# A change to a kernel

A Trainium2 kernel in Tile for eight cores. Each change is traced through the code before it is run; then its result is given, and at the end why.

## The inputs

From the reference program:

~~~python
D_MODEL = 1024
BATCH = 1
SEQ = 512
DEPTH = 1
CHUNK = 64
HEAD_DIM = 64
Q_BLOCK = 128
A_HEADS = 4
A_QK = A_HEADS * 2 * HEAD_DIM
A_WIDTH = A_HEADS * 2 * HEAD_DIM
B_HEADS = 8
B_KV_HEADS = 2
B_WINDOW_CHUNKS = 2
B_WIDTH = B_HEADS * HEAD_DIM
B_KV = B_KV_HEADS * HEAD_DIM
C_HEADS = 8
C_LEFT_CHUNKS = 8
C_WIDTH = C_HEADS * HEAD_DIM
C_MAX_REL = 256
C_REL_SIZE = C_MAX_REL + CHUNK
T5_BUCKETS = 32
T5_MAX_DIST = 128
D_FF = 2816
CONV_W = 3
N_BRANCHES = 3
EPS = 1e-6
NEG_INF = -1e30
IN_SIZES = [A_QK, A_QK, A_WIDTH, B_WIDTH, B_KV, B_KV, C_WIDTH, C_WIDTH, C_WIDTH]
IN_COLS = sum(IN_SIZES)
SPLIT_POINTS = [int(v) for v in np.cumsum(IN_SIZES)[:-1]]
kernel_name = "hybrid_gated_streaming_encoder"
_drawn_inputs = setup_float32
def setup_float32(seed: int = 0) -> dict:
    key = jax.random.key(0)
    ks = jax.random.split(key, 24)
    def nrm(k, shape, scale):
        return jax.random.normal(k, shape, jnp.float32) * scale
    return {
        'x': nrm(ks[0], (BATCH, SEQ, D_MODEL), 1.0),
        'w_in': nrm(ks[1], (DEPTH, D_MODEL, IN_COLS), D_MODEL ** -0.5),
        'lambda_q1': nrm(ks[2], (DEPTH, HEAD_DIM), 0.1),
        'lambda_k1': nrm(ks[3], (DEPTH, HEAD_DIM), 0.1),
        'lambda_q2': nrm(ks[4], (DEPTH, HEAD_DIM), 0.1),
        'lambda_k2': nrm(ks[5], (DEPTH, HEAD_DIM), 0.1),
        'subln_g': 1.0 + nrm(ks[6], (DEPTH, 2 * HEAD_DIM), 0.02),
        't5_table': nrm(ks[7], (T5_BUCKETS, A_HEADS + B_HEADS), 0.5),
        'sinks': nrm(ks[8], (DEPTH, B_HEADS), 0.5),
        'c_rel_table': nrm(ks[9], (DEPTH, C_REL_SIZE, C_HEADS), 0.5),
        'w_proj_a': nrm(ks[10], (DEPTH, A_WIDTH, D_MODEL), A_WIDTH ** -0.5),
        'w_proj_b': nrm(ks[11], (DEPTH, B_WIDTH, D_MODEL), B_WIDTH ** -0.5),
        'w_proj_c': nrm(ks[12], (DEPTH, C_WIDTH, D_MODEL), C_WIDTH ** -0.5),
        'w_gate': nrm(ks[13], (DEPTH, D_MODEL, N_BRANCHES * D_MODEL), D_MODEL ** -0.5),
        'b_gate': nrm(ks[14], (DEPTH, N_BRANCHES * D_MODEL), 0.1),
        'w_out': nrm(ks[15], (DEPTH, D_MODEL, D_MODEL), D_MODEL ** -0.5),
        'g_pre_mix': 1.0 + nrm(ks[16], (DEPTH, D_MODEL), 0.02),
        'g_post_mix': 1.0 + nrm(ks[17], (DEPTH, D_MODEL), 0.02),
        'g_pre_ffn': 1.0 + nrm(ks[18], (DEPTH, D_MODEL), 0.02),
        'g_post_ffn': 1.0 + nrm(ks[19], (DEPTH, D_MODEL), 0.02),
        'w_ffn_up': nrm(ks[20], (DEPTH, D_MODEL, 2 * D_FF), D_MODEL ** -0.5),
        'conv_w': nrm(ks[21], (DEPTH, CONV_W, 2 * D_FF), CONV_W ** -0.5),
        'conv_b': nrm(ks[22], (DEPTH, 2 * D_FF), 0.02),
        'w_ffn_down': nrm(ks[23], (DEPTH, D_FF, D_MODEL), D_FF ** -0.5),
    }
def setup_float32(seed=0):
    import zlib
    import numpy as np
    out = dict(_drawn_inputs(seed))
    spreads = {}
    factors = {'subln_g': 3.289,
     'sinks': 64.0,
     'g_post_mix': 3.477,
     'g_pre_ffn': 3.493,
     'g_post_ffn': 17.39,
     'conv_b': 3.564}
    for name, (base, spread) in spreads.items():
        noise = np.random.default_rng([zlib.crc32(name.encode()), seed]).standard_normal(out[name].shape)
        drawn = base * np.exp(spread * noise) if base else spread * noise
        out[name] = __import__('jax').numpy.asarray(drawn.astype(out[name].dtype))
    for name, factor in factors.items():
        out[name] = (out[name] * factor).astype(out[name].dtype)
    return out
def setup_inputs():
    return {k: jnp.asarray(v).astype(jnp.bfloat16) for k, v in setup_float32(0).items()}
~~~

## The kernel

This version passes the check below.

~~~python
import numpy as np
import ml_dtypes
import concourse.bass as bass
from concourse import mybir
BF = mybir.dt.bfloat16
F32 = mybir.dt.float32
AF = mybir.ActivationFunctionType
OP = mybir.AluOpType
GROUPS = [list(range(8))]
NEG = -1e30
def input_shard_spec():
    return {"w_ffn_down": (None, ("core_a", "core_b", "hbm"), None)}
def _consts():
    ident = np.eye(128, dtype=np.float32)
    anti = ident[::-1].copy()
    p = np.arange(128)
    quarter = (p[:, None] % 32 == p[None, :] % 32).astype(np.float32) / 1024.0
    mats = np.concatenate([ident, anti, quarter], axis=1).astype(ml_dtypes.bfloat16)
    rel = np.arange(640) - 511
    n = np.abs(rel)
    large = 8 + sum((n >= b).astype(np.int64) for b in (12, 16, 23, 32, 46, 64, 91))
    bucket = np.where(rel > 0, 16, 0) + np.where(n < 8, n, large)
    onehot = (np.arange(32)[:, None] == bucket[None, :]).astype(np.float32)
    table = np.zeros((2, 64, 1792), dtype=np.float32)
    table[0, :32, 0:640] = onehot
    table[0, :32, 640:1024] = onehot[:, 256:640]
    table[1, :32, 1408:1792] = onehot[:, 256:640]
    table[1, :, 1024:1088] = np.eye(64)
    table[1, 0, 1088:1343] = 1.0
    table[1, 63, 1343:1408] = 1.0
    onehot = table.reshape(2, 64 * 1792).astype(ml_dtypes.bfloat16)
    sel = np.zeros((8, 4, 128), dtype=np.float32)
    sel[:4, 0, :] = 1.0
    sel[4:, 0, :64] = 1.0
    sel[:4, 1, :] = -1.0
    sel[4:, 1, 64:] = 1.0
    sel[:4, 2, :] = 1.0
    sel[4:, 3, :] = 1.0
    expand = np.zeros((12, 3, 128), dtype=np.float32)
    for g in range(3):
        for q in range(4):
            expand[4 * g + q, g, 32 * q : 32 * q + 32] = 1.0
    return mats, onehot, expand.reshape(12, 384).astype(ml_dtypes.bfloat16), sel.reshape(8, 512).astype(ml_dtypes.bfloat16)
def kernel(tc, ins, outs):
    nc = tc.nc
    mats_np, onehot_np, expand_np, sel_np = _consts()
    expand_d = nc.inline_tensor(expand_np, name="c_expand")
    mats_d = nc.inline_tensor(mats_np, name="c_mats")
    onehot_d = nc.inline_tensor(onehot_np, name="c_onehot")
    sel_d = nc.inline_tensor(sel_np, name="c_sel")
    ps = nc.sync.partition_id()
    pg = nc.gpsimd.partition_id()
    pa = nc.scalar.partition_id()
    w_in, w_gate = ins["w_in"][0], ins["w_gate"][0]
    x, out = ins["x"][0], outs[0][0]
    with (
        tc.sbuf_pool(name="keep", bufs=1) as kp,
        tc.sbuf_pool(name="work", bufs=2) as wp,
        tc.psum_pool(name="banks", bufs=8) as pp,
    ):
        def keep(name, shape, dt=BF, tag=None):
            return kp.tile(shape, dt, name=name, tag=tag or name)
        def bank():
            return pp.tile([128, 512], F32, name="bank", tag="bank")
        def tbank():
            return pp.tile([128, 1024], BF, name="tbank", tag="bank")
        xt = [keep(f"xt{h}", [128, 2, 1024], tag=f"xd{h}") for h in range(2)]
        mats = keep("mats", [128, 384])
        ident, anti, quart_b = mats[:, 0:128], mats[:, 128:256], mats[:, 256:384]
        rows = keep("rows", [4, 128])
        grow1 = keep("grow1", [1, 1024], tag="wg")
        grow_b = keep("grow_b", [128, 1024], tag="wu")
        ones = keep("ones", [1, 128])
        xn = [keep(f"xn{h}", [32, 1024]) for h in range(2)]
        crows = keep("crows", [24, 128])
        warm = keep("warm", [128, 512])
        t5 = keep("t5", [32, 9])
        btab = keep("btab", [64, 1792])
        crel = keep("crel", [64, 5, 2])
        sel = keep("sel", [128, 4, 128])
        lamr = keep("lamr", [128, 4, 64])
        sink_b = keep("sink_b", [128, 1])
        base = ps * 128 + (ps // 4) * 1792
        wq = keep("wq", [128, 8, 128])
        wk = keep("wk", [128, 8, 128])
        wqkb = keep("wqkb", [128, 8, 128])
        wv = keep("wv", [128, 8, 192])
        wg = keep("wg", [128, 8, 3, 128])
        wpa = keep("wpa", [128, 4, 128])
        wpc = keep("wpc", [128, 4, 128])
        wpb = keep("wpb", [64, 8, 128])
        cw = ins["conv_w"][0]
        cb = ins["conv_b"][0:1, :]
        wo = keep("wo", [128, 8, 1024])
        expand = keep("expand", [12, 3, 128])
        grow_in = keep("grow_in", [12, 256])
        xr = [keep(f"xr{h}", [128, 256]) for h in range(2)]
        wu = keep("wu", [128, 8, 704])
        wd = keep("wd", [128, 3, 1024])
        def conv_loads():
            for g in range(2):
                s0 = ps * 352 + 2816 * g
                r0 = 12 * g
                for j in range(3):
                    nc.sync.dma_start(
                        crows[r0 + 2 * j : r0 + 2 * j + 2, :],
                        cw[j, bass.ds(s0, 256)].rearrange("(m c) -> m c", c=128),
                    )
                nc.sync.dma_start(crows[r0 + 6 : r0 + 9, 0:96], cw[:, bass.ds(s0 + 256, 96)])
                nc.sync.dma_start(
                    crows[r0 + 9 : r0 + 11, :], cb[0, bass.ds(s0, 256)].rearrange("(m c) -> m c", c=128)
                )
                nc.sync.dma_start(crows[r0 + 11 : r0 + 12, 0:96], cb[:, bass.ds(s0 + 256, 96)])
        def load_cols(dst, src, start, n):
            nc.sync.dma_start(dst, src[:, bass.ds(start, n)].rearrange("(k p) c -> p k c", p=128))
        def first_loads():
            nc.vector.memset(warm[:], 0.0)
            nc.vector.memset(ones[:], 1.0)
            nc.vector.memset(crows[:], 0.0)
            nc.gpsimd.memset(nhalf[:], -0.5)
            for a in range(2):
                nc.sync.dma_start(xt[0][:, a, :], x[128 * a : 128 * a + 128, :])
            nc.scalar.dma_start(grow1[:], ins["g_pre_mix"][:, :])
            nc.scalar.dma_start(mats[:], mats_d[:, :])
            nc.scalar.dma_start(
                btab[:], onehot_d[bass.ds(pa // 4, 1), :].rearrange("o (p c) -> (o p) c", p=64)
            )
            nc.gpsimd.dma_start(
                crel[:], ins["c_rel_table"][0][:, bass.ds(pg % 4 * 2, 2)].rearrange("(j p) h -> p j h", p=64)
            )
            nc.gpsimd.dma_start(t5[:], ins["t5_table"][:, bass.ds(pg % 4, 9)])
            load_cols(wq[:], w_in, base, 128)
            load_cols(wk[:], w_in, base + 512, 128)
            nc.sync.dma_start(xt[1][:], x[256:512, :].rearrange("(a p) d -> p a d", p=128))
        def qkb_loads():
            load_cols(wqkb[:, :, 0:64], w_in, ps * 64 + 1536, 64)
            load_cols(wqkb[:, :, 64:128], w_in, (ps // 4) * 64 + 2048, 64)
        def sel_loads():
            nc.gpsimd.dma_start(sel[:], sel_d[bass.ds(pg, 1), :].to_broadcast([128, 512]))
            nc.gpsimd.dma_start(sink_b[:], ins["sinks"][0:1, bass.ds(pg, 1)].to_broadcast([128, 1]))
        def lam_loads():
            for j, nm in enumerate(("lambda_q1", "lambda_k1", "lambda_q2", "lambda_k2")):
                nc.gpsimd.dma_start(lamr[:, j, :], ins[nm][0:1, :].to_broadcast([128, 64]))
        def row_loads():
            nc.gpsimd.dma_start(
                rows[0:3, :], ins["b_gate"][0].rearrange("(b c) -> b c", c=1024)[:, bass.ds(pg * 128, 128)]
            )
            nc.gpsimd.dma_start(rows[3:4, :], ins["subln_g"][:, :])
        def second_loads():
            load_cols(wv[:, :, 0:128], w_in, base + 1024, 128)
            load_cols(wv[:, :, 128:192], w_in, (ps // 4) * 64 + 2176, 64)
            for b in range(3):
                load_cols(wg[:, :, b, :], w_gate, ps * 128 + 1024 * b, 128)
            for dst, nm, rowp in ((wpb, "w_proj_b", 64), (wpa, "w_proj_a", 128), (wpc, "w_proj_c", 128)):
                nc.sync.dma_start(
                    dst[:], ins[nm][0][:, bass.ds(ps * 128, 128)].rearrange("(k p) c -> p k c", p=rowp)
                )
            nc.sync.dma_start(expand[:], expand_d[:, :].rearrange("r (g p) -> r g p", g=3))
            for j, nm in enumerate(("g_post_mix", "g_pre_ffn", "g_post_ffn")):
                nc.sync.dma_start(grow_in[4 * j : 4 * j + 4, :], ins[nm][0].rearrange("(q c) -> q c", c=256))
            nc.sync.dma_start(wo[:], ins["w_out"][0].rearrange("(k p) c -> p k c", p=128))
            conv_loads()
            for h in range(2):
                xsrc = x[bass.ds(ps * 16 + 256 * h, 16), :]
                nc.sync.dma_start(
                    xn[h][:],
                    bass.AP(xsrc.tensor, xsrc.offset, [[128 * 1024, 2], [1024, 16], [1, 1024]]),
                )
            for g in range(2):
                load_cols(wu[:, :, 352 * g : 352 * g + 352], ins["w_ffn_up"][0], ps * 352 + 2816 * g, 352)
        def wd_loads():
            nc.gpsimd.dma_start(wd[:, 0:2, :], ins["w_ffn_down"][0][0:256, :].rearrange("(m p) c -> p m c", p=128))
            nc.gpsimd.dma_start(wd[0:96, 2, :], ins["w_ffn_down"][0][256:352, :])
        grow = {nm: keep("row_" + nm, [128, 256]) for nm in ("g_post_mix", "g_pre_ffn", "g_post_ffn")}
        def expand_rows():
            for j, nm in enumerate(("g_post_mix", "g_pre_ffn", "g_post_ffn")):
                pb = bank()
                nc.tensor.matmul(pb[:, 0:256], expand[:, j, :], grow_in[:], start=True, stop=True)
                nc.scalar.activation(grow[nm][:], pb[:, 0:256], AF.Copy, scale=0.5 if j == 0 else 1.0)
        yac = [keep(f"yac{h}", [128, 8, 256]) for h in range(2)]
        ybr = [keep(f"ybr{h}", [64, 8, 256]) for h in range(2)]
        mixr = [keep(f"mixr{h}", [128, 8, 32]) for h in range(2)]
        u2r = [keep(f"u2r{h}", [128, 8, 256]) for h in range(2)]
        dnr = [keep(f"dnr{h}", [128, 8, 256]) for h in range(2)]
        fin = [keep(f"fin{h}", [128, 8, 256]) for h in range(2)]
        shared = [t[:] for pair in (yac, ybr, mixr, u2r, dnr, fin) for t in pair]
        sel_f = keep("sel_f", [128, 2], F32)
        is_a, is_c = sel_f[:, 0:1], sel_f[:, 1:2]
        sink_f = keep("sink_f", [128, 1], F32)
        quart = keep("quart", [128, 128], F32)
        cols = keep("cols", [128, 4], F32)
        ccol = keep("ccol", [128, 24], F32)
        diag = keep("diag", [128, 3, 128])
        nhalf = keep("nhalf", [128, 2], F32)
        hs = [[keep(f"hs{g}{m}", [128, 514]) for m in range(3)] for g in range(2)]
        def late_consts():
            nc.vector.tensor_copy(quart[:], quart_b)
            for g in range(2):
                for m in range(3):
                    nc.gpsimd.memset(hs[g][m][:, 0:2], 0.0)
        def rsqrt(dst, src, eps):
            if eps:
                nc.vector.tensor_scalar(dst, src, eps, None, OP.add)
            nc.gpsimd.tensor_tensor(dst, dst, nhalf[:, 0 : dst.shape[-1]], OP.pow)
        def run(*gens):
            live = list(gens)
            while live:
                for g in list(live):
                    try:
                        next(g)
                    except StopIteration:
                        live.remove(g)
        def warm_up(n):
            pb = bank()
            for _ in range(n):
                nc.tensor.matmul(pb[:, :], warm[:, 0:128], warm[:], start=True, stop=True)
        ut = [keep(f"ut{h}", [128, 8, 256]) for h in range(2)]
        xss = {}
        xgs = {}
        def g_bcast():
            for j in range(2):
                pb = bank()
                nc.tensor.matmul(pb[:], ones[:], grow1[:, 512 * j : 512 * j + 512], start=True, stop=True)
                nc.vector.tensor_copy(grow_b[:, 512 * j : 512 * j + 512], pb[:])
        def x_stats(h):
            ss = wp.tile([128, 2], F32, name="xss")
            for a in range(2):
                ja = wp.tile([128, 1024], BF, name="junka", tag="pt")
                nc.scalar.activation(ja[:], xt[h][:, a, :], AF.Square, scale=1.0 / 32.0, accum_out=ss[:, a : a + 1])
                nc.gpsimd.tensor_scalar(ss[:, a : a + 1], ss[:, a : a + 1], 1e-6, None, OP.add)
                nc.gpsimd.tensor_tensor(ss[:, a : a + 1], ss[:, a : a + 1], nhalf[:, 0:1], OP.pow)
            xss[h] = ss
        def x_g(h):
            xgs[h] = []
            for a in range(2):
                nc.vector.tensor_tensor(xt[h][:, a, :], xt[h][:, a, :], grow_b[:], OP.mult)
        xs_t = {}
        def x_scale(h):
            for a in range(2):
                xs = wp.tile([128, 1024], BF, name="xs")
                nc.vector.tensor_scalar(xs[:], xt[h][:, a, :], xss[h][:, a : a + 1], None, OP.mult)
                xs_t[h, a] = xs
        def prep_x(h):
            for a in range(2):
                xs = xs_t[h, a]
                sl = slice(128 * a, 128 * a + 128)
                for g in range(2):
                    tb = tbank()
                    for k in range(4):
                        nc.tensor.transpose(
                            tb[:, 128 * k : 128 * k + 128], xs[:, 512 * g + 128 * k : 512 * g + 128 * k + 128], ident
                        )
                    dst = ut[h][:, 4 * g : 4 * g + 4, sl]
                    src = tb[:, 0:512].rearrange("p (k t) -> p k t", k=4)
                    (nc.scalar.copy if g == 0 else nc.vector.tensor_copy)(dst, src)
                yield
        m_ac = [keep(f"m_ac{m}", [128, 512], BF) for m in range(2)]
        m_b = keep("m_b", [128, 256], BF)
        gall = keep("gall", [2, 640], tag="wd")
        gall_b = keep("gall_b", [1, 384])
        hank = keep("hank", [128, 1280])
        def bias_a():
            eye = btab[:, 1024:1088]
            mm = nc.tensor.matmul
            lo, hi, hb = bank(), bank(), bank()
            c = lambda j: crel[:, j, :]
            ta = t5[:, 0:1].to_broadcast([32, 2])
            mm(lo[0:2, :], ta, btab[0:32, 0:512], start=True, stop=False)
            mm(lo[0:2, 0:255], c(0), btab[:, 1088:1343], start=False, stop=False)
            for j in range(4):
                mm(lo[0:2, 255 + 64 * j : 319 + 64 * j], c(j), eye, start=False, stop=False)
            mm(lo[0:2, 511:512], c(4), eye[:, 0:1], start=False, stop=True)
            mm(hi[0:2, 0:128], ta, btab[0:32, 512:640], start=True, stop=False)
            mm(hi[0:2, 0:63], c(4), eye[:, 1:64], start=False, stop=False)
            mm(hi[0:2, 63:128], c(4), btab[:, 1343:1408], start=False, stop=True)
            mm(hb[0:1, 0:384], t5[:, 4:5], btab[0:32, 640:1024], start=True, stop=False)
            mm(hb[0:1, 0:384], t5[:, 8:9], btab[0:32, 1408:1792], start=False, stop=True)
            nc.scalar.copy(gall[:, 512:640], hi[0:2, 0:128])
            nc.vector.tensor_copy(gall[:, 0:512], lo[0:2, :])
            nc.scalar.copy(gall_b[:], hb[0:1, 0:384])
        def bias_b():
            for m in range(3):
                n = 512 if m < 2 else 256
                src = gall[m : m + 1, 0:128] if m < 2 else gall_b[:, 0:128]
                src = bass.AP(src.tensor, src.offset, [list(src.ap[0]), [1, 128], [1, n]])
                nc.sync.dma_start(hank[:, 512 * m : 512 * m + n], src)
        def bias_c(m):
            n = 512 if m < 2 else 256
            pb = bank()
            nc.tensor.matmul(pb[:, 0:n], anti, hank[:, 512 * m : 512 * m + n], start=True, stop=True)
            dst = m_ac[m] if m < 2 else m_b
            nc.scalar.copy(dst[:], pb[:, 0:n])
            if m < 2:
                nc.vector.memset(m_ac[m][0:64, 448:512], NEG)
            else:
                nc.vector.memset(m_b[0:64, 0:64], NEG)
                nc.vector.memset(m_b[0:64, 192:256], NEG)
                nc.vector.memset(m_b[64:128, 0:128], NEG)
        qt = keep("qt", [128, 512])
        kt = keep("kt", [128, 512])
        qb = keep("qb", [64, 512])
        kb = keep("kb", [64, 512])
        v0 = keep("v0", [128, 4, 128])
        v1 = keep("v1", [128, 4, 128])
        vb = keep("vb", [128, 4, 64])
        a1 = keep("a1", [128, 128])
        gcol = keep("gcol", [128, 1], F32)
        dots = keep("dots", [128, 2], F32)
        ee = keep("lamexp", [128, 2], F32)
        def sel_prep():
            nc.vector.tensor_copy(sel_f[:, 0:1], sel[:, 2, 0:1])
            nc.vector.tensor_copy(sel_f[:, 1:2], sel[:, 3, 0:1])
            nc.vector.tensor_copy(sink_f[:], sink_b[:])
        def lam_dots():
            junk = keep("lamjunk", [128, 64], F32)
            for j in range(2):
                nc.vector.tensor_tensor_reduce(
                    junk[:], lamr[:, 2 * j, :], lamr[:, 2 * j + 1, :], 1.0, 0.0, OP.mult, OP.add, dots[:, j : j + 1]
                )
            nc.scalar.activation(ee[:], dots[:], AF.Exp)
        def lam_prep():
            lam = keep("lam", [128, 1], F32)
            nc.vector.tensor_tensor(lam[:], ee[:, 0:1], ee[:, 1:2], OP.subtract)
            nc.vector.tensor_scalar(lam[:], lam[:], 0.2, None, OP.add)
            nc.vector.tensor_scalar(lam[:], lam[:], is_a, is_c, OP.mult, OP.add)
            nc.vector.tensor_scalar(a1[:], sel[:, 1, :], lam[:], None, OP.mult)
        def col_prep():
            tp = tbank()
            nc.tensor.transpose(tp[:, 0:4], rows[:], ident[0:4, 0:4])
            nc.vector.tensor_copy(cols[:], tp[:, 0:4])
            nc.vector.tensor_scalar(gcol[:], cols[:, 3:4], 0.8, is_a, OP.mult, OP.mult)
            nc.vector.tensor_scalar(gcol[:], gcol[:], is_c, None, OP.add)
            nc.vector.tensor_scalar(cols[:, 0:3], cols[:, 0:3], 0.5, None, OP.mult)
        def conv_prep():
            tp = tbank()
            nc.tensor.transpose(tp[:, 0:24], crows[:], ident[0:24, 0:24])
            nc.vector.tensor_copy(ccol[:], tp[:, 0:24])
        def diag_prep():
            for j in range(3):
                nc.vector.tensor_scalar(diag[:, j, :], ident, ccol[:, 6 + j : 7 + j], None, OP.mult)
        def in_qk(h):
            sl = slice(256 * h, 256 * h + 256)
            for wt, kind in ((wq, "q"), (wk, "k"), (wqkb, "b")):
                pb = bank()
                for k in range(8):
                    nc.tensor.matmul(pb[:, 0:256], wt[:, k, :], ut[h][:, k, :], start=k == 0, stop=k == 7)
                if kind == "q":
                    nc.scalar.activation(qt[:, sl], pb[:, 0:256], AF.Copy, scale=0.125)
                elif kind == "k":
                    (nc.scalar.copy if h else nc.vector.tensor_copy)(kt[:, sl], pb[:, 0:256])
                else:
                    nc.scalar.activation(qb[:, sl], pb[0:64, 0:256], AF.Copy, scale=0.125)
                    (nc.scalar.copy if h else nc.vector.tensor_copy)(kb[:, sl], pb[64:128, 0:256])
                yield
        def in_v(h):
            for a in range(2):
                t = 2 * h + a
                pb = bank()
                for k in range(8):
                    nc.tensor.matmul(
                        pb[:, 0:192], ut[h][:, k, 128 * a : 128 * a + 128], wv[:, k, :], start=k == 0, stop=k == 7
                    )
                nc.vector.tensor_tensor(v0[:, t, :], pb[:, 0:128], sel[:, 0, :], OP.mult)
                nc.vector.tensor_tensor(v1[:, t, :], pb[:, 0:128], a1[:], OP.mult)
                nc.vector.tensor_copy(vb[:, t, :], pb[:, 128:192])
                yield
        ysa = [keep(f"ysa{h}", [128, 256]) for h in range(2)]
        ysb = [keep(f"ysb{h}", [64, 256]) for h in range(2)]
        att = [{}, {}]
        def spans(t):
            n = 128 * (t + 1)
            nb = 128 if t == 0 else 256
            return [(0, n), (512, n), (1024, nb)], 128 * t + 128 - nb
        def att_start(h):
            st = att[h]
            st["mx"] = wp.tile([128, 6], F32, name="mx")
            st["ng"] = wp.tile([128, 6], F32, name="ng")
            st["sm"] = wp.tile([128, 8], F32, name="sm")
            st["rc"] = wp.tile([128, 6], F32, name="rc")
            st["sp"] = [wp.tile([128, 1280], F32, name="sp") for _ in range(2)]
            st["pr"] = [wp.tile([128, 1280], BF, name="pr") for _ in range(2)]
            st["pt"] = [None, None]
        def score(h, a, m):
            st = att[h]
            t = 2 * h + a
            q0 = 128 * t
            sps, kb0 = spans(t)
            o, w = sps[m]
            sb = bank()
            if m < 2:
                r = slice(64 * m, 64 * m + 64)
                nc.tensor.matmul(sb[:, 0:w], qt[r, q0 : q0 + 128], kt[r, 0:w], start=True, stop=True)
                bias = m_ac[m][:, 512 - w : 512]
                init = -3.0e38
            else:
                nc.tensor.matmul(sb[:, 0:w], qb[:, q0 : q0 + 128], kb[:, kb0 : kb0 + w], start=True, stop=True)
                bias = m_b[:, 256 - w : 256]
                init = sink_f[:]
            c = 3 * a + m
            nc.vector.tensor_tensor_reduce(
                st["sp"][a][:, o : o + w], sb[:, 0:w], bias, 1.0, init, OP.add, OP.max, st["mx"][:, c : c + 1]
            )
            nc.vector.tensor_scalar(st["ng"][:, c : c + 1], st["mx"][:, c : c + 1], -1.0, None, OP.mult)
        def expo(h, a, m):
            st = att[h]
            sm = st["sm"]
            c = 3 * a + m
            o, w = spans(2 * h + a)[0][m]
            nc.scalar.activation(
                st["pr"][a][:, o : o + w],
                st["sp"][a][:, o : o + w],
                AF.Exp,
                bias=st["ng"][:, c : c + 1],
                accum_out=sm[:, c : c + 1],
            )
            if m == 2:
                nc.scalar.activation(sm[:, 6 + a : 7 + a], sink_f[:], AF.Exp, bias=st["ng"][:, c : c + 1])
        def recips(h):
            st = att[h]
            sm = st["sm"]
            for a in range(2):
                nc.vector.tensor_tensor(
                    sm[:, 3 * a + 2 : 3 * a + 3], sm[:, 3 * a + 2 : 3 * a + 3], sm[:, 6 + a : 7 + a], OP.add
                )
            nc.vector.reciprocal(st["rc"][:], sm[:, 0:6])
        def p_trans(h, a, m, eng):
            st = att[h]
            t = 2 * h + a
            if st["pt"][a] is None:
                st["pt"][a] = wp.tile([128, 10, 128], BF, name="pt", tag="pt")
            n = t + 1 if m < 2 else (1 if t == 0 else 2)
            tb = tbank()
            for j in range(n):
                nc.tensor.transpose(
                    tb[:, 128 * j : 128 * j + 128],
                    st["pr"][a][:, 512 * m + 128 * j : 512 * m + 128 * j + 128],
                    ident,
                )
            src = tb[:, 0 : 128 * n].rearrange("p (k t) -> p k t", t=128)
            (nc.scalar.copy if eng else nc.vector.tensor_copy)(st["pt"][a][:, 4 * m : 4 * m + n, :], src)
        def p_v(h):
            st = att[h]
            ys = wp.tile([128, 2, 128], F32, name="ys")
            yn = wp.tile([128, 2, 192], BF, name="yn")
            ss = wp.tile([128, 2], F32, name="yss")
            junk = wp.tile([128, 128], F32, name="yj")
            for a in range(2):
                t = 2 * h + a
                nk = t + 1
                nj = 1 if t == 0 else 2
                kb0 = spans(t)[1] // 128
                pt = st["pt"][a]
                rc = st["rc"]
                ob = bank()
                for m, vt in ((0, v0), (1, v1)):
                    for j in range(nk):
                        nc.tensor.matmul(
                            ob[:, 128 * m : 128 * m + 128],
                            pt[:, 4 * m + j, :],
                            vt[:, j, :],
                            start=j == 0,
                            stop=j == nk - 1,
                        )
                ob2 = bank()
                for j in range(nj):
                    nc.tensor.matmul(
                        ob2[:, 0:64], pt[:, 8 + j, :], vb[:, kb0 + j, :], start=j == 0, stop=j == nj - 1
                    )
                nc.vector.tensor_scalar(ys[:, a, :], ob[:, 0:128], rc[:, 3 * a : 3 * a + 1], None, OP.mult)
                nc.vector.scalar_tensor_tensor(
                    ys[:, a, :], ob[:, 128:256], rc[:, 3 * a + 1 : 3 * a + 2], ys[:, a, :], OP.mult, OP.add
                )
                nc.scalar.activation(yn[:, a, 128:192], ob2[:, 0:64], AF.Copy, scale=rc[:, 3 * a + 2 : 3 * a + 3])
                nc.vector.tensor_tensor_reduce(
                    junk[:], ys[:, a, :], ys[:, a, :], 1.0 / 128.0, 1e-5, OP.mult, OP.add, ss[:, a : a + 1]
                )
                yield
            rsqrt(ss[:], ss[:], None)
            st["yn"] = yn
            yield
            nc.vector.tensor_scalar(ss[:], ss[:], is_a, is_c, OP.mult, OP.add)
            for a in range(2):
                nc.vector.tensor_scalar(yn[:, a, 0:128], ys[:, a, :], ss[:, a : a + 1], None, OP.mult)
            st["yn"] = yn
        def y_out(h):
            yn = att[h]["yn"]
            tb = tbank()
            for a in range(2):
                nc.tensor.transpose(tb[0:64, 128 * a : 128 * a + 128], yn[:, a, 128:192], ident)
            nc.scalar.copy(ysb[h][:], tb[0:64, 0:256])
            tb = tbank()
            for a in range(2):
                nc.tensor.transpose(tb[:, 128 * a : 128 * a + 128], yn[:, a, 0:128], ident)
            nc.vector.tensor_scalar(ysa[h][:], tb[:, 0:256], gcol[:], None, OP.mult)
        th = [keep(f"th{h}", [128, 3, 256], F32, tag=("btab", "hank")[h]) for h in range(2)]
        def gates(h):
            for b in (1, 0, 2):
                pb = bank()
                for k in range(8):
                    nc.tensor.matmul(pb[:, 0:256], wg[:, k, b, :], ut[h][:, k, :], start=k == 0, stop=k == 7)
                nc.scalar.activation(th[h][:, b, :], pb[:, 0:256], AF.Tanh, scale=0.5, bias=cols[:, b : b + 1])
                yield
        mixs = [keep(f"mixs{h}", [128, 256]) for h in range(2)]
        def proj_mix(h):
            parts = {}
            for b, wt, rhs, nk, o in ((1, wpb, ybr, 8, 0), (0, wpa, yac, 4, 0), (2, wpc, yac, 4, 4)):
                pb = bank()
                for k in range(nk):
                    nc.tensor.matmul(pb[:, 0:256], wt[:, k, :], rhs[h][:, o + k, :], start=k == 0, stop=k == nk - 1)
                pm = wp.tile([128, 256], F32, name=f"pm{b}")
                nc.vector.scalar_tensor_tensor(pm[:], th[h][:, b, :], 1.0, pb[:, 0:256], OP.add, OP.mult)
                parts[b] = pm
                if b == 0:
                    nc.gpsimd.tensor_tensor(parts[1][:], parts[0][:], parts[1][:], OP.add)
                yield
            nat = lambda ap: ap.rearrange("p (a s i) -> p a s i", a=2, s=8)
            nc.vector.tensor_tensor(
                mixs[h][:].rearrange("p (s a i) -> p a s i", a=2, s=8), nat(parts[1][:]), nat(parts[2][:]), OP.add
            )
        hres = [keep(f"hres{h}", [128, 256], F32) for h in range(2)]
        xrg = [keep(f"xrg{h}", [128, 256], F32) for h in range(2)]
        u2s = [keep(f"u2s{h}", [128, 256]) for h in range(2)]
        stat = [keep(f"stat{h}", [128, 4], F32) for h in range(2)]
        def res_stats(h):
            pb = bank()
            for q in range(4):
                nc.tensor.matmul(
                    pb[32 * q : 32 * q + 32, 0:256],
                    ident[0:32, 0:32],
                    xn[h][:, 256 * q : 256 * q + 256],
                    start=True,
                    stop=True,
                    tile_position=(0, 32 * q),
                )
            nc.vector.tensor_copy(xr[h][:], pb[:, 0:256])
            junk = wp.tile([128, 256], BF, name="qj")
            nc.scalar.activation(junk[:], xr[h][:], AF.Square, accum_out=stat[h][:, 3:4])
        def res_gain(h):
            nc.gpsimd.tensor_tensor(xrg[h][:], xr[h][:], grow["g_pre_ffn"][:], OP.mult)
        def out_norm(h):
            zb = bank()
            for r in range(8):
                for q in range(4):
                    nc.tensor.matmul(
                        zb[32 * q : 32 * q + 32, 0:256],
                        mixr[h][:, r, :],
                        wo[:, r, 256 * q : 256 * q + 256],
                        start=r == 0,
                        stop=r == 7,
                        tile_position=(0, 32 * q),
                    )
            st = stat[h]
            j0 = wp.tile([128, 256], BF, name="qj")
            zg = wp.tile([128, 256], F32, name="zg")
            nc.vector.tensor_tensor(zg[:], zb[:, 0:256], grow["g_post_mix"][:], OP.mult)
            nc.scalar.activation(j0[:], zb[:, 0:256], AF.Square, scale=0.5, accum_out=st[:, 0:1])
            j1 = wp.tile([128, 256], BF, name="qk")
            nc.scalar.activation(j1[:], zg[:], AF.Square, accum_out=st[:, 1:2])
            j2 = wp.tile([128, 256], BF, name="ql")
            nc.vector.tensor_tensor_reduce(j2[:], zg[:], xr[h][:], 2.0, 0.0, OP.mult, OP.add, st[:, 2:3])
            zgg = wp.tile([128, 256], F32, name="zgg")
            nc.vector.tensor_tensor(zgg[:], zg[:], grow["g_pre_ffn"][:], OP.mult)
            yield
            pb = bank()
            nc.tensor.matmul(pb[:, 0:4], quart[:], st[:], start=True, stop=True)
            sm = wp.tile([128, 4], F32, name="osm")
            nc.vector.tensor_scalar(sm[:], pb[:, 0:4], 1e-6, None, OP.add)
            rs = wp.tile([128, 2], F32, name="ors")
            nc.gpsimd.tensor_tensor(rs[:, 0:1], sm[:, 0:1], nhalf[:, 0:1], OP.pow)
            yield
            t1 = wp.tile([128, 1], F32, name="ot")
            nc.vector.tensor_scalar(t1[:], pb[:, 1:2], rs[:, 0:1], pb[:, 2:3], OP.mult, OP.add)
            nc.vector.tensor_scalar(t1[:], t1[:], rs[:, 0:1], sm[:, 3:4], OP.mult, OP.add)
            nc.gpsimd.tensor_tensor(rs[:, 1:2], t1[:], nhalf[:, 0:1], OP.pow)
            nc.vector.scalar_tensor_tensor(zgg[:], zgg[:], rs[:, 0:1], xrg[h][:], OP.mult, OP.add)
            yield
            u = wp.tile([128, 256], BF, name="u2")
            nc.vector.tensor_scalar(u[:], zgg[:], rs[:, 1:2], None, OP.mult)
            yield
            tb = tbank()
            for j in range(2):
                nc.tensor.transpose(tb[:, 128 * j : 128 * j + 128], u[:, 128 * j : 128 * j + 128], ident)
            nc.vector.tensor_copy(
                u2s[h][:].rearrange("p (q j t) -> p j q t", q=4, j=2),
                tb[:, 0:256].rearrange("p (j q t) -> p j q t", j=2, q=4),
            )
            nc.vector.scalar_tensor_tensor(hres[h][:], zg[:], rs[:, 0:1], xr[h][:], OP.mult, OP.add)
        act = [[keep(f"act{h}{m}", [128, 256]) for m in range(3)] for h in range(2)]
        msz = (128, 128, 96)
        def ffn_mm(h, m, g):
            rhs = u2r[h][:].rearrange("p r (k a i) -> p k a r i", k=8, a=2)
            n = msz[m]
            pb = bank()
            o = 352 * g + 128 * m
            for k in range(8):
                nc.tensor.matmul(
                    pb[0:n, 0:256].rearrange("p (a r i) -> p a r i", a=2, r=8),
                    wu[:, k, o : o + n],
                    rhs[:, k],
                    start=k == 0,
                    stop=k == 7,
                )
            hh = hs[g][m]
            c0 = 256 * h
            nc.scalar.copy(hh[0:n, c0 + 2 : c0 + 258], pb[0:n, 0:256])
            if g == 1 or m < 2:
                tap, bia = taps(m, g)
                acc = wp.tile([128, 256], F32, name=f"cv{g}")
                nc.scalar.activation(acc[0:n, :], pb[0:n, 0:256], AF.Identity, scale=tap[2], bias=bia)
                for j in (1, 0):
                    nc.vector.scalar_tensor_tensor(
                        acc[0:n, :], hh[0:n, c0 + j : c0 + j + 256], tap[j], acc[0:n, :], OP.mult, OP.add
                    )
                accs[h, m, g] = acc
        accs = {}
        def taps(m, g):
            n, r0 = msz[m], 12 * g
            if m < 2:
                tap = [ccol[0:n, r0 + 2 * j + m : r0 + 2 * j + m + 1] for j in range(3)]
                return tap, ccol[0:n, r0 + 9 + m : r0 + 10 + m]
            return [ccol[0:n, r0 + 6 + j : r0 + 7 + j] for j in range(3)], ccol[0:n, r0 + 11 : r0 + 12]
        def ffn_act(h, m):
            n, c0 = msz[m], 256 * h
            ge = wp.tile([128, 256], F32, name="ge")
            if m == 2:
                pb = bank()
                for j in range(3):
                    nc.tensor.matmul(
                        pb[0:n, 0:256],
                        diag[0:n, j, 0:n],
                        hs[0][m][0:n, c0 + j : c0 + j + 256],
                        start=j == 0,
                        stop=j == 2,
                    )
                nc.scalar.activation(ge[0:n, :], pb[0:n, 0:256], AF.Gelu_apprx_tanh, bias=taps(m, 0)[1])
            else:
                nc.scalar.activation(ge[0:n, :], accs[h, m, 0][0:n, :], AF.Gelu_apprx_tanh)
            nc.vector.tensor_tensor(act[h][m][0:n, :], ge[0:n, :], accs[h, m, 1][0:n, :], OP.mult)
        def ffn_up(h):
            ffn_mm(h, 0, 1)
            yield
            ffn_mm(h, 0, 0)
            yield
            ffn_mm(h, 1, 1)
            yield
            ffn_act(h, 0)
            ffn_mm(h, 1, 0)
            yield
            ffn_mm(h, 2, 1)
            yield
            ffn_act(h, 1)
            ffn_mm(h, 2, 0)
            yield
        dns = [None, None]
        def ffn_down(h):
            dns[h] = keep(f"dns{h}", [128, 4, 2, 256], tag=f"xd{h}")
            tiles = [(a, c) for a in range(2) for c in range(2)]
            pbs = {}
            def mm(t, m):
                a, c = t
                if t not in pbs:
                    pbs[t] = bank()
                nc.tensor.matmul(
                    pbs[t][:, :],
                    act[h][m][0 : msz[m], 128 * a : 128 * a + 128],
                    wd[0 : msz[m], m, 512 * c : 512 * c + 512],
                    start=m == 0,
                    stop=m == 2,
                )
            mm(tiles[0], 0)
            mm(tiles[1], 0)
            ffn_act(h, 2)
            mm(tiles[2], 0)
            mm(tiles[3], 0)
            for t in tiles:
                mm(t, 1)
            for t in tiles:
                mm(t, 2)
                a, c = t
                dst = dns[h][:, 2 * c : 2 * c + 2, a, :]
                src = pbs[t][:].rearrange("p (q f) -> p q f", q=2)
                if c == 0:
                    nc.vector.tensor_copy(dst, src)
                else:
                    nc.scalar.copy(dst, src)
                yield
        ofin = [keep(f"ofin{h}", [128, 256]) for h in range(2)]
        def final(h):
            zb = bank()
            for r in range(8):
                nc.tensor.matmul(zb[:, 0:256], ident, dnr[h][:, r, :], start=r == 0, stop=r == 7)
            junk = wp.tile([128, 256], BF, name="qj")
            ss = wp.tile([128, 1], F32, name="fss")
            nc.scalar.activation(junk[:], zb[:, 0:256], AF.Square, accum_out=ss[:])
            zg = wp.tile([128, 256], F32, name="zg")
            nc.vector.tensor_tensor(zg[:], zb[:, 0:256], grow["g_post_ffn"][:], OP.mult)
            pb = bank()
            nc.tensor.matmul(pb[:, 0:1], quart[:], ss[:], start=True, stop=True)
            rs = wp.tile([128, 1], F32, name="frs")
            nc.vector.tensor_scalar(rs[:], pb[:, 0:1], 1e-6, None, OP.add)
            nc.gpsimd.tensor_tensor(rs[:], rs[:], nhalf[:, 0:1], OP.pow)
            nc.vector.scalar_tensor_tensor(ofin[h][:], zg[:], rs[:], hres[h][:], OP.mult, OP.add)
        def store(h, eng):
            for a in range(2):
                r0 = 256 * h + 128 * a
                eng.dma_start(
                    out[r0 : r0 + 128, :].rearrange("p (q c) -> p q c", q=4),
                    fin[h][:].rearrange("p (q a) c -> p q a c", a=2)[:, :, a, :],
                )
        with (
            tc.collective(replica_groups=GROUPS, shared_outs=shared, sems=12) as cc,
            tc.manual_schedule(),
        ):
            sems = list(cc.sems)
            def send(dst, src, **how):
                s = sems.pop(0)
                inc = cc.remote_dma_broadcast_einops(dst, src, remote_sem=s, **how)
                cc.wait_inc(s, inc, acquire=[dst])
            def send_y(h):
                send(ybr[h][:], ysb[h][:], repeat="R p f -> S p R f")
                send(yac[h][:], ysa[h][:], repeat="R p f -> S p R f")
            def send_mix(h):
                send(mixr[h][:], mixs[h][:], rearrange="R p (S f) -> S p R f")
            def send_u2(h):
                send(u2r[h][:], u2s[h][:], repeat="R p f -> S p R f")
            def send_dn(h):
                send(
                    dnr[h][:],
                    dns[h][:].rearrange("p q a c -> p (q a) c"),
                    rearrange="R (S i) b c -> S (b i) R c",
                )
            def send_fin(h):
                send(fin[h][:], ofin[h][:], repeat="R (b i) c -> S (R i) b c", sizes={"b": 8})
            first_loads()
            warm_up(7)
            g_bcast()
            warm_up(6)
            x_stats(0)
            x_g(0)
            x_scale(0)
            sel_loads()
            lam_loads()
            qkb_loads()
            px = prep_x(0)
            next(px)
            next(px)
            bias_a()
            bias_b()
            second_loads()
            qk = in_qk(0)
            x_g(1)
            x_stats(1)
            row_loads()
            next(qk)
            next(qk)
            sel_prep()
            x_scale(1)
            run(qk)
            bias_c(0)
            bias_c(1)
            att_start(0)
            px = prep_x(1)
            score(0, 0, 0)
            score(0, 0, 1)
            expo(0, 0, 0)
            next(px)
            score(0, 1, 0)
            score(0, 1, 1)
            bias_c(2)
            expo(0, 0, 1)
            lam_dots()
            next(px)
            expo(0, 1, 0)
            score(0, 0, 2)
            score(0, 1, 2)
            expo(0, 1, 1)
            lam_prep()
            expo(0, 0, 2)
            expo(0, 1, 2)
            v = in_v(0)
            next(v)
            p_trans(0, 0, 0, 0)
            p_trans(0, 0, 1, 1)
            run(v)
            p_trans(0, 1, 0, 0)
            p_trans(0, 1, 1, 1)
            p_trans(0, 0, 2, 0)
            p_trans(0, 1, 2, 1)
            recips(0)
            qk = in_qk(1)
            next(qk)
            pv = p_v(0)
            next(pv)
            next(pv)
            next(qk)
            next(pv)
            col_prep()
            att_start(1)
            score(1, 0, 0)
            run(pv)
            score(1, 0, 1)
            g0 = gates(0)
            next(g0)
            y_out(0)
            send_y(0)
            score(1, 1, 0)
            late_consts()
            run(qk)
            expo(1, 0, 0)
            expo(1, 0, 1)
            score(1, 1, 1)
            score(1, 0, 2)
            score(1, 1, 2)
            next(g0)
            expo(1, 1, 0)
            expo(1, 1, 1)
            expo(1, 0, 2)
            expo(1, 1, 2)
            run(g0)
            pm0 = proj_mix(0)
            next(pm0)
            for m in range(3):
                p_trans(1, 0, m, m % 2)
            next(pm0)
            run(pm0)
            send_mix(0)
            expand_rows()
            res_stats(0)
            res_stats(1)
            res_gain(0)
            res_gain(1)
            run(in_v(1))
            for m in range(3):
                p_trans(1, 1, m, m % 2)
            recips(1)
            pv = p_v(1)
            next(pv)
            on0 = out_norm(0)
            next(on0)
            next(pv)
            g1 = gates(1)
            next(g1)
            next(on0)
            next(pv)
            next(on0)
            run(pv)
            next(on0)
            run(g1)
            y_out(1)
            send_y(1)
            run(on0)
            send_u2(0)
            conv_prep()
            diag_prep()
            wd_loads()
            pm1 = proj_mix(1)
            run(pm1)
            send_mix(1)
            up0 = ffn_up(0)
            next(up0)
            on1 = out_norm(1)
            next(up0)
            next(on1)
            next(up0)
            next(on1)
            next(up0)
            next(on1)
            next(on1)
            next(up0)
            run(on1)
            send_u2(1)
            run(up0)
            run(ffn_down(0))
            send_dn(0)
            up1 = ffn_up(1)
            for _ in range(4):
                next(up1)
            final(0)
            send_fin(0)
            run(up1)
            run(ffn_down(1))
            send_dn(1)
            store(0, nc.gpsimd)
            warm_up(8)
            final(1)
            send_fin(1)
            store(1, nc.sync)
~~~

## The check

Each version is built for the chip and then run in the instruction-level simulator with its race detector on. The run must end, and the outputs must be finite and agree with the reference within bounds. A version can fail by a data race, a semaphore race, a deadlock, NaN or inf, wrong values, a read of memory that it has not written, or a refusal by the build. The simulator fills memory that was never written with NaN and refuses most reads of bytes that still belong to an earlier tile. Tile gives a tile its slot at its first write; tiles of one tag take their slots in the order in which the code first writes them, while other ready work may be reordered; a deadlock over slots is found when the kernel is built. The race detector takes semaphore waits and drains, with what follows from them, as order. Queue order serves between TensorE's matmuls and transposes, except in the row-tile case below; on another engine it does not order a compute instruction's write after an earlier compute instruction's read, whatever the distance. It also counts as data races, when nothing orders them, two engines on one PSUM bank and 32-partition quadrant, reads included; two matmuls from different row tiles of one tiling mode into one bank and quadrant; and two Pool instructions in which different Q7 cores both read or both write the same 16 partitions, the cores being counted from each operand's start partition. A wait on an engine's compute instruction covers its earlier compute instructions. Most reads of SBUF or PSUM bytes last written under another tensor's name are refused, padding included.

## Change 1, to the kernel above

~~~diff
--- before.py
+++ after.py
@@ -190,7 +190,7 @@
         quart = keep("quart", [128, 128], F32)
         cols = keep("cols", [128, 4], F32)
         ccol = keep("ccol", [128, 24], F32)
-        diag = keep("diag", [128, 3, 128])
+        diag = keep("diag", [128, 2, 3, 128])
         nhalf = keep("nhalf", [128, 2], F32)
         hs = [[keep(f"hs{g}{m}", [128, 514]) for m in range(3)] for g in range(2)]
         def late_consts():
@@ -336,8 +336,10 @@
             nc.tensor.transpose(tp[:, 0:24], crows[:], ident[0:24, 0:24])
             nc.vector.tensor_copy(ccol[:], tp[:, 0:24])
         def diag_prep():
-            for j in range(3):
-                nc.vector.tensor_scalar(diag[:, j, :], ident, ccol[:, 6 + j : 7 + j], None, OP.mult)
+            for m in range(2):
+                for j in range(3):
+                    c = 2 * j + 1 if m == 0 else 6 + j
+                    nc.vector.tensor_scalar(diag[:, m, j, :], ident, ccol[:, c : c + 1], None, OP.mult)
         def in_qk(h):
             sl = slice(256 * h, 256 * h + 256)
             for wt, kind in ((wq, "q"), (wk, "k"), (wqkb, "b")):
@@ -603,15 +605,32 @@
             hh = hs[g][m]
             c0 = 256 * h
             nc.scalar.copy(hh[0:n, c0 + 2 : c0 + 258], pb[0:n, 0:256])
-            if g == 1 or m < 2:
+            if g == 1 or not on_pe(h, m):
                 tap, bia = taps(m, g)
                 acc = wp.tile([128, 256], F32, name=f"cv{g}")
                 nc.scalar.activation(acc[0:n, :], pb[0:n, 0:256], AF.Identity, scale=tap[2], bias=bia)
-                for j in (1, 0):
-                    nc.vector.scalar_tensor_tensor(
-                        acc[0:n, :], hh[0:n, c0 + j : c0 + j + 256], tap[j], acc[0:n, :], OP.mult, OP.add
+                accs[h, m, g] = acc
+        def on_pe(h, m):
+            return m == 2 or (h == 0 and m == 1)
+        def ffn_conv(h, m, g):
+            n, c0 = msz[m], 256 * h
+            if g == 0 and on_pe(h, m):
+                pb = bank()
+                for j in range(3):
+                    nc.tensor.matmul(
+                        pb[0:n, 0:256],
+                        diag[0:n, m - 1, j, 0:n],
+                        hs[0][m][0:n, c0 + j : c0 + j + 256],
+                        start=j == 0,
+                        stop=j == 2,
                     )
-                accs[h, m, g] = acc
+                accs[h, m, 0] = pb
+                return
+            acc, tap = accs[h, m, g], taps(m, g)[0]
+            for j in (1, 0):
+                nc.vector.scalar_tensor_tensor(
+                    acc[0:n, :], hs[g][m][0:n, c0 + j : c0 + j + 256], tap[j], acc[0:n, :], OP.mult, OP.add
+                )
         accs = {}
         def taps(m, g):
             n, r0 = msz[m], 12 * g
@@ -620,37 +639,11 @@
                 return tap, ccol[0:n, r0 + 9 + m : r0 + 10 + m]
             return [ccol[0:n, r0 + 6 + j : r0 + 7 + j] for j in range(3)], ccol[0:n, r0 + 11 : r0 + 12]
         def ffn_act(h, m):
-            n, c0 = msz[m], 256 * h
+            n = msz[m]
             ge = wp.tile([128, 256], F32, name="ge")
-            if m == 2:
-                pb = bank()
-                for j in range(3):
-                    nc.tensor.matmul(
-                        pb[0:n, 0:256],
-                        diag[0:n, j, 0:n],
-                        hs[0][m][0:n, c0 + j : c0 + j + 256],
-                        start=j == 0,
-                        stop=j == 2,
-                    )
-                nc.scalar.activation(ge[0:n, :], pb[0:n, 0:256], AF.Gelu_apprx_tanh, bias=taps(m, 0)[1])
-            else:
-                nc.scalar.activation(ge[0:n, :], accs[h, m, 0][0:n, :], AF.Gelu_apprx_tanh)
+            bias = taps(m, 0)[1] if on_pe(h, m) else 0.0
+            nc.scalar.activation(ge[0:n, :], accs[h, m, 0][0:n, 0:256], AF.Gelu_apprx_tanh, bias=bias)
             nc.vector.tensor_tensor(act[h][m][0:n, :], ge[0:n, :], accs[h, m, 1][0:n, :], OP.mult)
-        def ffn_up(h):
-            ffn_mm(h, 0, 1)
-            yield
-            ffn_mm(h, 0, 0)
-            yield
-            ffn_mm(h, 1, 1)
-            yield
-            ffn_act(h, 0)
-            ffn_mm(h, 1, 0)
-            yield
-            ffn_mm(h, 2, 1)
-            yield
-            ffn_act(h, 1)
-            ffn_mm(h, 2, 0)
-            yield
         dns = [None, None]
         def ffn_down(h):
             dns[h] = keep(f"dns{h}", [128, 4, 2, 256], tag=f"xd{h}")
@@ -669,6 +662,7 @@
                 )
             mm(tiles[0], 0)
             mm(tiles[1], 0)
+            ffn_conv(h, 2, 0)
             ffn_act(h, 2)
             mm(tiles[2], 0)
             mm(tiles[3], 0)
@@ -856,28 +850,43 @@
             pm1 = proj_mix(1)
             run(pm1)
             send_mix(1)
-            up0 = ffn_up(0)
-            next(up0)
             on1 = out_norm(1)
-            next(up0)
+            ffn_mm(0, 0, 1)
+            ffn_mm(0, 0, 0)
             next(on1)
-            next(up0)
+            ffn_mm(0, 1, 1)
             next(on1)
-            next(up0)
+            ffn_conv(0, 0, 1)
             next(on1)
+            ffn_mm(0, 1, 0)
+            ffn_conv(0, 0, 0)
             next(on1)
-            next(up0)
+            ffn_mm(0, 2, 1)
+            ffn_act(0, 0)
             run(on1)
             send_u2(1)
-            run(up0)
+            ffn_conv(0, 1, 1)
+            ffn_conv(0, 1, 0)
+            ffn_act(0, 1)
+            ffn_mm(0, 2, 0)
+            ffn_conv(0, 2, 1)
             run(ffn_down(0))
             send_dn(0)
-            up1 = ffn_up(1)
-            for _ in range(4):
-                next(up1)
+            ffn_mm(1, 0, 1)
+            ffn_conv(1, 0, 1)
+            ffn_mm(1, 0, 0)
+            ffn_conv(1, 0, 0)
+            ffn_mm(1, 1, 1)
+            ffn_conv(1, 1, 1)
+            ffn_act(1, 0)
+            ffn_mm(1, 1, 0)
             final(0)
             send_fin(0)
-            run(up1)
+            ffn_conv(1, 1, 0)
+            ffn_mm(1, 2, 1)
+            ffn_conv(1, 2, 1)
+            ffn_act(1, 1)
+            ffn_mm(1, 2, 0)
             run(ffn_down(1))
             send_dn(1)
             store(0, nc.gpsimd)
~~~

### Trace

1. The hunks in order.
   - `diag` grows from [128,3,128] to [128,2,3,128] in BF, which is 768 more bytes per partition.
   - `diag_prep` fills two blocks, with column `2*j+1` or `6+j` of `ccol`.
   - `ffn_mm` keeps the bank matmuls, the `hs` copy and the Identity write into `acc` (tags `cv0` and `cv1`, pool `work`, bufs=2). The two vector taps leave it.
   - `on_pe` and `ffn_conv` are new. `ffn_conv` holds either three diag matmuls into a bank or the two vector taps.
   - `ffn_act` reads `accs`, with `bias` an AP or 0.0. `ffn_up` goes away.
   - `ffn_down` gains `ffn_conv(h, 2, 0)`.
   - The main sequence is unrolled, with new places for `ffn_mm`, `ffn_conv` and `ffn_act`. No semaphore or send changes.

2. Are the diag columns right? `taps(1, 0)` names columns 2j+1 with r0 = 0: 1, 3, 5. The new block 0 uses 1, 3, 5. `taps(2, 0)` names 6, 7, 8, and block 1 uses 6, 7, 8. The reader takes `diag[0:n, m - 1, j, 0:n]`, so m=1 reads block 0 and m=2 reads block 1. All six slices are written in `diag_prep()`, after `conv_prep()`. The values are right.

3. Does the convolution on the array equal the vector form? For (h=0, m=1), `hs[0][1]` is [128,514]. The reads start at 0, 1 and 2 and are 256 wide, so the last column is 257. Columns 0 and 1 come from `late_consts`, and 2..257 from the copy in `ffn_mm(0, 1, 0)`, which is unconditional. The bias comes through `bias=taps(m, 0)[1]`. The taps are held in BF, as block m=2 already holds them. For (h=1, m=1), `on_pe` is false, `acc` carries tap 2 and the bias, and the vector adds taps 1 and 0 from columns 257 and 256 on, which half 0 wrote. The values agree.

4. Does each `ffn_act` find its operands finished? Half 0: `ffn_conv(0,0,1)` and `(0,0,0)` precede `ffn_act(0,0)`; `(0,1,1)` and `(0,1,0)` precede `ffn_act(0,1)`; `(0,2,1)` comes before `ffn_down(0)`, whose own line does `(0,2,0)`. Half 1: `(1,0,1)` and `(1,0,0)` precede `ffn_act(1,0)`; `(1,1,1)` and `(1,1,0)` precede `ffn_act(1,1)`; `(1,2,1)` is before `ffn_down(1)`. Each key of `accs` is set before it is read. `accs[h,m,0]` may be a bank, and `[0:n, 0:256]` fits both the [128,512] bank and the [128,256] tile.

5. Is any operand illegal? The matmul writes 256 fp32 columns, inside one 2 KiB bank. ScalarE may read PSUM and takes an immediate or pointer bias by the Trainium skill's page on ScalarE. The bank comes from the rotating tag of 8, is read by the gelu soon afterwards, and no other open group shares it. `out_norm` is advanced four times and then run, which matches its four yields.

6. Do the slots of `cv1` rotate without a cycle? There are two. The first write of each tile is the ScalarE `nc.scalar.activation(acc[0:n, :], ...)`, and the last read is the VectorE `tensor_tensor` in `ffn_act`, which takes `accs[h, m, 1]`.
   - `ffn_mm(0, 0, 1)`: tile 1, slot 0.
   - `ffn_mm(0, 1, 1)`: tile 2, slot 1.
   - `ffn_mm(0, 2, 1)`: tile 3, needing slot 0 or 1 free.
   - `ffn_act(0, 0)`: the last read of tile 1, on the line after.

   Tile 2 is released only by `ffn_act(0, 1)`, later still. So tile 3's first write comes in code before either release. Previously `ffn_act(h, 0)` stood ahead of `ffn_mm(h, 2, 1)`.

7. Does that close into a circle? The Identity write of tile 3 waits for the `tensor_tensor` of `ffn_act(0, 0)` on VectorE. That one needs `ge`, written by the gelu on ScalarE, and the gelu stands behind the Identity write in ScalarE's code order. The block is under `tc.manual_schedule()`; if each engine's order is kept there, ScalarE waits on VectorE, which waits on a later ScalarE instruction. The Trainium skill's page on PSUM states that the ScalarE queue is strict FIFO, so nothing at run time lifts the gelu past a stalled write.

8. Could the build emit the gelu first? Its data does not depend on tile 3: it reads `accs[0,0,0]`, finished by `ffn_conv(0,0,0)`, and a `ge` slot is free. A scheduler that reorders ready work on one engine would escape. The unchanged code gives one comparison: the `wu` loads in `second_loads()` share the one slot of tag `wu` with `grow_b`, which `x_g(1)` reads later in code. There the waiting write is a DMA on the sync queue and the release is on VectorE, and `x_g(1)` needs only the `xt[1]` load issued earlier on sync. That case passes even with every engine in code order, so it shows no reordering within one engine. The definition of `manual_schedule` is not printed.

9. Remaining rotation. `cv0`: tile 1 is (0,0,0), tile 2 (1,0,0), tile 3 (1,1,0); tile 1 was released by `ffn_act(0,0)`. `cv1` in half 1: tile 4 follows `ffn_act(0,1)`, tile 5 follows `ffn_act(0,2)` in `ffn_down(0)`, and tile 6 follows `ffn_act(1,0)`. All are closed; only tile 3 is early.

10. Weighing. Values, columns, banks and coverage close. The one open place is the third `cv1` tile in `ffn_mm(0, 2, 1)` before `ffn_act(0, 0)`. With ScalarE in the hand-written order it is a cycle over two slots, found at the build; only reordering inside ScalarE would save it. The forecast is a deadlock, with some doubt kept for that freedom.

Verdict before the run: it deadlocks (chance of passing: 30 in 100).

### Result

The version deadlocked.

~~~text
concourse.bass_interp.DeadlockException: Deadlock detected!
Tile cv1_1106 (needed by I-1107, InstActivation from kernel.py::611) is waiting for a slot of tag 'cv1' (without tag= or offset=, a tile's tag is its name) of pool 'work' (bufs=2); all of that tag's slots are held by cv1_1000, cv1_1067.
If the tiles on a line above must be live at the same time, raise bufs= for their tag or give some of them another tag.
Core 0, ins I-1109, InstActivation from kernel.py::645 deadlocked waiting for instruction I-1107, InstActivation from kernel.py::611 to start in instruction I-1109
Core 0, ins I-1110, InstTensorTensor from kernel.py::646 deadlocked waiting for instruction I-1109, InstActivation from kernel.py::645 to complete in instruction I-1110
Core 0, ins I-1114, InstTensorCopy from kernel.py::585 deadlocked waiting for instruction I-1110, InstTensorTensor from kernel.py::646 to start in instruction I-1114
Core 0, ins I-1115, InstTensorScalarPtr from kernel.py::589 deadlocked waiting for instruction I-1114, InstTensorCopy from kernel.py::585 to start in instruction I-1115
Core 0, ins I-1116, InstRemoteDMABroadcastHostgenTriggerAnt from kernel.py::711 deadlocked waiting for instruction I-1114, InstTensorCopy from kernel.py::585 to complete in instruction I-1116
Core 0, ins I-1117, InstRemoteWaitInc from kernel.py::712 deadlocked waiting for instruction I-1116, InstRemoteDMABroadcastHostgenTriggerAnt from kernel.py::711 to complete in instruction I-1117
Core 0, ins I-1118, InstTensorScalarPtr from kernel.py::631 deadlocked waiting for instruction I-1115, InstTensorScalarPtr from kernel.py::589 to start in instruction I-1118
Core 0, ins I-1119, InstTensorScalarPtr from kernel.py::631 deadlocked waiting for instruction I-1118, InstTensorScalarPtr from kernel.py::631 to complete in instruction I-1119
Core 0, ins I-1125, InstActivation from kernel.py::645 deadlocked waiting for instruction I-1109, InstActivation from kernel.py::645 to start in instruction I-1125
[cut]
~~~

## Trying a fix

Steps 6 and 7 found this fault: tile cv1_1106, written by I-1107, needs cv1_1000 or cv1_1067, while gelu I-1109 stands behind I-1107 and feeds the releasing I-1110. A repair must place `ffn_act(0, 0)` before `ffn_mm(0, 2, 1)`; `bufs=2` can stay.

~~~diff
--- before.py
+++ after.py
@@ -862,6 +862,6 @@
             ffn_conv(0, 0, 0)
             next(on1)
+            ffn_act(0, 0)
             ffn_mm(0, 2, 1)
-            ffn_act(0, 0)
             run(on1)
             send_u2(1)
~~~

The gelu and product of `ffn_act(0, 0)` now precede the third `cv1` write, and both accumulators are finished by then. Tiles 4, 5 and 6 follow `ffn_act(0, 1)`, `ffn_act(0, 2)` and `ffn_act(1, 0)`; `cv0` and `ge` also rotate behind their readers. No space is added. The remaining risk is a race or wrong value that the build-time deadlock hid, above all in the new bank-held convolution; its coverage and bank use appear sound. Chance of passing: 90 in 100.

The patched version passed the check.

The pass confirms that releasing a `cv1` slot before its third write removes the deadlock, and that no second fault shows behind it; the patched version was not run on a chip. The patch cures the fault and keeps the rest of the change. It gives up only the placing of `ffn_mm(0, 2, 1)` ahead of `ffn_act(0, 0)`, so its Identity write follows that product. A third `cv1` slot, at 1 KiB more per partition, is another place to mend if that space is first freed elsewhere, so the word "must" in the try was too strict: the order of the two calls is one repair, not the only one.

## Why change 1 failed

The deciding rule comes from the message: in this hand-scheduled block, an instruction whose tile has no slot holds back the later ones in its engine's written order, so a release that depends on one of those never comes. In the kernel before the change, `ffn_up` ran `ffn_act(h, 0)` before `ffn_mm(h, 2, 1)`, so a slot was released first in code order.

On a chip. The build stops while the instructions are being ordered, so no program exists and nothing reaches a chip.

The trace in hindsight. The forecast of a deadlock was right, by the real cause; steps 6 and 7 decided it. The doubt in step 8, whether the build could emit the gelu first, is settled: the message shows ScalarE's written order kept here, although the definition of `tc.manual_schedule()` is not printed. Step 9's account of the remaining rotation agrees with the patched version, which keeps two slots and passes. The values argued in steps 2 to 4 are borne out too, since the patched version computes with the same lines and only exchanges two calls.

To carry over. When a hand-scheduled sequence is reordered, list for each pool tag the first writes and last reads in the new order, and check that no first write beyond `bufs` stands ahead, on its own engine, of the needed release or of an instruction that this release depends on, by data or by the kept order of another engine.
